# A change to a kernel

A Trainium2 kernel in Tile. Each change is traced through the code before it is run; then its result is given, and at the end why.

## The inputs

From the reference program:

~~~python
D_MODEL = 1024
BATCH = 1
SEQ = 1024
DEPTH = 2
N_EVEN = (DEPTH + 1) // 2
N_ODD = DEPTH // 2
DN_ALPHA = (2.0 * DEPTH) ** 0.25
DN_BETA = (8.0 * DEPTH) ** -0.25
RNN_WIDTH = D_MODEL // 2
RNN_HEADS = 8
RNN_HEAD_DIM = RNN_WIDTH // RNN_HEADS
CONV_WIDTH = 4
RG_C = 8.0
MLA_HEADS = 8
MLA_NOPE = 64
MLA_ROPE = 32
MLA_V = 64
MLA_Q_RANK = D_MODEL // 4
MLA_KV_RANK = D_MODEL // 8
MLA_WIDTH = MLA_HEADS * MLA_V
ROPE_THETA = 10000.0
Q_BLOCK = 128
AB_WIDTH = RNN_WIDTH + MLA_WIDTH
AB_IN = RNN_WIDTH + AB_WIDTH + MLA_Q_RANK + MLA_KV_RANK + MLA_ROPE
SSD_INNER = 2 * D_MODEL
SSD_HEAD_DIM = 64
SSD_HEADS = SSD_INNER // SSD_HEAD_DIM
SSD_GROUPS = 4
SSD_STATE = 128
SSD_CHUNK = 128
SSD_CONV_DIM = SSD_INNER + 2 * SSD_GROUPS * SSD_STATE
SSD_IN = SSD_INNER + SSD_CONV_DIM + SSD_HEADS
DEPTH_2 = 1
HEAD_DIM = 64
W_CONV = D_MODEL // 2
W_ATTN = D_MODEL - W_CONV
N_CONV_GROUPS = W_CONV // HEAD_DIM
N_ATTN_HEADS = W_ATTN // HEAD_DIM
CONV_K = 3
D_FF = 4 * D_MODEL
def setup_inputs(seed=0):
    out = dict(first_inputs(seed))
    for name, value in second_inputs(seed + 1).items():
        if name != "x":
            out[name + "_2"] = value
    return out
def setup_inputs(seed=0):
    import zlib
    import numpy as np
    out = dict(_drawn_inputs(seed))
    spreads = {}
    factors = {'ab_gate_a_b': 8.0,
     'ab_gate_x_b': 8.0,
     'mla_q_norm': 8.0,
     'mla_kv_norm': 8.0,
     'ssd_conv_b': 3.063,
     'g_ple_2': 39.678,
     'ab_conv_b': 2.729}
    for name, (base, spread) in spreads.items():
        noise = np.random.default_rng([zlib.crc32(name.encode()), seed]).standard_normal(out[name].shape)
        drawn = base * np.exp(spread * noise) if base else spread * noise
        out[name] = __import__('jax').numpy.asarray(drawn.astype(out[name].dtype))
    for name, factor in factors.items():
        out[name] = (out[name] * factor).astype(out[name].dtype)
    return out
~~~

## The kernel

This version passes the check below. Parts that the changes do not touch are left out, as marked.

~~~python
import math
from contextlib import ExitStack, contextmanager
import concourse.bass as bass
import concourse.tile as tile
from concourse import mybir
from concourse._compat import with_exitstack
F32 = mybir.dt.float32
F32R = mybir.dt.float32r
I32 = mybir.dt.int32
AF = mybir.ActivationFunctionType
A = mybir.AluOpType
AX = mybir.AxisListType
PSUM = bass.MemoryType.PSUM
T = 1024
D = 1024
# ... lines 16 to 22 stand in the diff
INV_FREQ = [
    1.0, 0.5623413324356079, 0.3162277638912201, 0.17782793939113617,
    0.10000000149011612, 0.05623412877321243, 0.0316227748990059, 0.017782794311642647,
# ... lines 26 to 29 left out
_VN = [("conv_w", 16), ("conv_b", 4), ("ga_b", 4), ("gx_b", 4), ("lam", 4), ("qn", 2), ("kvn", 1),
       ("ln1_g", 8), ("ln1_b", 8), ("sconv_w", 96), ("sconv_b", 24), ("dt_b", 1), ("a_log", 1),
# ... lines 32 to 38 left out
class K:
    def __init__(self, ctx, tc, d, taps, stop):
        self.tc, self.nc, self.d = tc, tc.nc, d
        self.ctx = ctx
        self.taps, self.stop = taps, stop
        nc = self.nc
        self.cp = ctx.enter_context(tc.tile_pool(name="cp", bufs=1))
        self.wp = ctx.enter_context(tc.tile_pool(name="wp", bufs=3))
# ... lines 47 to 53 stand in the diff
    @contextmanager
    def phase(self, ns, nh, nt=2, npv=0):
        self.ns, self.nh, self.nt, self.npv = ns, nh, nt, npv
        with ExitStack() as c:
            pool = lambda nm, **kw: c.enter_context(self.tc.tile_pool(name=self.nm(nm), bufs=1, reuse_waits="tile", **kw))
            self.ph = pool("ph")
            self.ap = pool("ap")
            self.pp = pool("pp", space=PSUM)
            yield
    def v(self, name, i=0, n=1):
        o, _ = VEC[name]
        return self.vec[:, o + i:o + i + n]
    def mark(self, s):
        MARKS.append((s, self.uid))
    def nm(self, s):
        self.uid += 1
        return f"{s}_{self.uid}"
    def tap(self, name, ap):
        if name in self.taps:
            self.nc.sync.dma_start(self.taps[name], ap)
    def P(self, nm, w=T):
        return self.ap.tile([128, w], F32, tag="P", bufs=self.ns, name=self.nm(nm))
    def R(self, nm):
        return self.ap.tile([128, T], F32R, tag="P", bufs=self.ns, name=self.nm(nm))
    def g(self):
        return self.pp.tile([128, T], F32, tag="g", bufs=2, name=self.nm("g"))
    def t1(self):
        return self.pp.tile([128, HN], F32, tag="t", bufs=self.nt, name=self.nm("t"))
    def u1(self):
        return self.pp.tile([128, HN], F32, tag="u", bufs=4 - self.nt - self.npv, name=self.nm("u"))
    @staticmethod
    def hs(t):
        return [t[:, 0:HN], t[:, HN:T]]
    def prs(self, hi, lo):
        return self.hs(hi), self.hs(lo)
# ... lines 89 to 98 left out
    def X(self):
        return [self.prs(hi, lo) for hi, lo in zip(self.XH, self.XL)]
    def weights(self, ap, kt):
        nc = self.nc
        out = []
        for c in range(0, kt, 4):
            n = min(4, kt - c) * 128
            raw = self.wp.tile([128, HN], F32, tag="wr", bufs=3, name=self.nm("wr"))
            hi = self.wp.tile([128, HN], F32R, tag="wh", bufs=3, name=self.nm("wh"))
            lo = self.wp.tile([128, HN], F32R, tag="wl", bufs=3, name=self.nm("wl"))
# ... lines 109 to 114 left out
    def mm3(self, ps, w, a, start, stop):
        nc = self.nc
        nc.tensor.matmul(ps, w[0], a[0], start=start, stop=False)
        nc.tensor.matmul(ps, w[0], a[1], start=False, stop=False)
        nc.tensor.matmul(ps, w[1], a[0], start=False, stop=stop)
# ... lines 120 to 123 left out
    def gemm_full(self, ap, act, kt=None):
        w = self.weights(ap, kt or len(act))
        ps = self.g()
        self.gemm2(ps, w, act)
        return ps
    def halves(self, ws, act):
        out = [self.P("hv") for w in ws]
        for n in range(2):
            for o, w in zip(out, ws):
                ps = self.t1()
                self.gemm(ps, self.weights(w, len(act)), act, n)
                self.nc.scalar.copy(o[:, n * HN:n * HN + HN], ps)
        return out
    def gemm2(self, ps, w, act):
        kt = len(w)
        for k in range(kt):
            for n in range(2):
                s = slice(n * HN, n * HN + HN)
                self.mm3(ps[:, s], w[k], (act[k][0][n], act[k][1][n]), k == 0, k == kt - 1)
    def lo(self, eng, out, src, hi):
        eng.tensor_tensor(out, src, hi.bitcast(F32), op=A.subtract)
    def consts(self):
        nc, cp, d = self.nc, self.cp, self.d
        self.ident = cp.tile([128, 128], F32, name="ident")
# ... lines 148 to 157 stand in the diff
        nc, n = self.nc, out.shape[0]
        nc.scalar.preload_act_table_set("natural_log_exp_and_others")
        nc.scalar.activation(out, ps, AF.Ln, scale=scale, bias=self.eps_ap(eps)[:n])
        nc.scalar.activation(out, out, AF.Exp, scale=-0.5, bias=self.eps_ap(math.log(times))[:n] if times != 1.0 else 0.0)
    def eps_ap(self, eps):
        if not hasattr(self, "_eps"):
            self._eps = {}
        if eps not in self._eps:
            t = self.cp.tile([128, 1], F32, name=self.nm("eps"))
# ... lines 167 to 169 left out
    def rope_tables(self):
        nc = self.nc
        R = slice(64, 128)
        pi = self.ap.tile([128, T], I32, tag="P", bufs=self.ns, name="pos_i")
# ... lines 174 to 177 left out
        nc.vector.tensor_copy(ang[R], pi[R])
        nc.vector.tensor_scalar(ang[R], ang[R], fc[R, 0:1], None, op0=A.mult)
        kk = self.P("kk")
        nc.vector.tensor_scalar(kk[R], ang[R], 0.15915494309189535, 12582912.0, op0=A.mult, op1=A.add)
        nc.vector.tensor_scalar(kk[R], kk[R], -12582912.0, None, op0=A.add)
        c1 = 6.28125
        r1 = 2 * math.pi - c1
        c2 = math.floor(r1 * 2 ** 17) / 2 ** 17
        c3 = r1 - c2
        for c in (c1, c2, c3):
            nc.vector.scalar_tensor_tensor(ang[R], kk[R], -c, ang[R], op0=A.mult, op1=A.add)
        nc.vector.tensor_scalar(ang[R], ang[R], math.pi - 1e-6, -math.pi + 1e-6, op0=A.min, op1=A.max)
        cs = self.cs = self.P("cs")
        nc.vector.scalar_tensor_tensor(ang[64:96], ang[64:96], -1.0, ang[64:96], op0=A.mult, op1=A.max)
        hp = self.ph.tile([128, 1], F32, name="hp")
# ... lines 193 to 260 stand in the diff
        hb = self.ph.tile([128, 8], F32, name="half_b")
        nc.vector.tensor_scalar(hb[:, 0:4], v("ga_b", 0, 4), 0.5, None, op0=A.mult)
        nc.vector.tensor_scalar(hb[:, 4:8], v("gx_b", 0, 4), 0.5, None, op0=A.mult)
        sp = self.ph.tile([128, 16], F32, name="sp")
# ... lines 265 to 268 left out
        nc.vector.tensor_tensor(sp[:, 0:4], sp[:, 0:4], sp[:, 8:12], op=A.add)
# ... lines 270 to 272 left out
        wgh, wgl = R("wgh"), R("wgl")
        nc.sync.dma_start(wg, self.d["w_gate"])
        nc.scalar.copy(wgh, wg)
        self.lo(nc.gpsimd, wgl, wg, wgh)
        ys, st = [], {}
        def conv(i):
            ps = self.gemm_full(wi[4 + i], X)
            xb = P("xb")
            nc.scalar.copy(xb, ps)
            xc = P("xc")
            nc.scalar.activation(xc, ps, AF.Identity, scale=v("conv_w", 12 + i), bias=v("conv_b", i))
            for k in range(3):
                s = 3 - k
                nc.vector.scalar_tensor_tensor(xc[:, s:], xb[:, :T - s], v("conv_w", 4 * k + i), xc[:, s:], op0=A.mult, op1=A.add)
            xch, xcl = R("xch"), R("xcl")
            nc.scalar.copy(xch, xc)
            self.lo(nc.gpsimd, xcl, xc, xch)
            st[i] = xc, xch, xcl
        def rec(i):
            xc, xch, xcl = st.pop(i)
            tg = [P("ta"), P("ti")]
            for j in range(2):
                c = (j * 4 + i) * 128
                w = [(wgh[:, c:c + 128], wgl[:, c:c + 128])]
                for n in range(2):
                    ps = self.t1()
                    self.gemm(ps, w, [self.prs(xch, xcl)], n)
                    nc.scalar.activation(tg[j][:, n * HN:n * HN + HN], ps, AF.Tanh, scale=0.5, bias=hb[:, 4 * j + i:4 * j + i + 1])
            ta, ti = tg
            nc.vector.scalar_tensor_tensor(ti, ti, 1.0, xc, op0=A.add, op1=A.mult)
            u, e = P("u"), P("e")
            nc.scalar.activation(u, ta, AF.Tanh, scale=sp[:, 4 + i:5 + i], bias=sp[:, 4 + i:5 + i])
            nc.scalar.activation(e, ta, AF.Exp, scale=sp[:, 8 + i:9 + i], bias=sp[:, 8 + i:9 + i])
            nc.vector.tensor_scalar(e, e, 0.5, 0.5, op0=A.mult, op1=A.add)
            nc.vector.scalar_tensor_tensor(ta, u, 1.0, e, op0=A.add, op1=A.mult)
            nc.vector.scalar_tensor_tensor(e, ta, 2.0, e, op0=A.subtract, op1=A.mult)
            nc.vector.scalar_tensor_tensor(ta, u, 1.0, e, op0=A.subtract, op1=A.mult)
# ... lines 310 to 324 stand in the diff
            ps = self.t1()
            for p in range(4):
                nc.tensor.transpose(ps[:, p * 128:p * 128 + 128], vf[p][:, kt * 128:kt * 128 + 128], self.ident)
            o = dst[kt].rearrange("p (h c d) -> p h c d", h=8, c=2)
            s = ps.rearrange("p (h d) -> p h d", h=8)
            nc.scalar.copy(o[:, :, 0, :], s)
            self.lo(nc.vector, o[:, :, 1, :], s, o[:, :, 0, :])
    def av(self, h, sb, Pn, V, PT, out):
        nc = self.nc
        if sb % 2 == 0:
            self.pv = self.u1() if not self.npv else self.pp.tile([128, HN], F32, tag="pv", bufs=self.npv, name=self.nm("pv"))
        pv = self.pv[:, sb % 2 * 256:sb % 2 * 256 + 256]
        nk = 2 * sb + 2
        for k0 in range(0, nk, 2):
            ps = self.t1()
            th, tl = PT[self.pt_i // 2 % 2]
            o = self.pt_i % 2 * HN
            self.pt_i += 1
            last = k0 + 2 == nk
            for j in range(2):
                for qi in range(2):
                    if last and j == 1 and qi == 0:
                        continue
                    c = j * 256 + qi * 128
                    nc.tensor.transpose(ps[:, c:c + 128], Pn[qi][:, (k0 + j) * 128:(k0 + j) * 128 + 128], self.ident)
            for x in [slice(0, 256), slice(384, 512)] if last else [slice(0, 512)]:
                y = slice(o + x.start, o + x.stop)
                nc.scalar.copy(th[:, y], ps[:, x])
                self.lo(nc.vector, tl[:, y], ps[:, x], th[:, y])
            for j in range(2):
                kt = k0 + j
                w = V[kt][:, h * 128:h * 128 + 128]
                c0 = 128 if kt == nk - 1 else 0
                s = slice(o + j * 256 + c0, o + j * 256 + 256)
                nc.tensor.matmul(pv[:, c0:256], w, th[:, s], start=kt == 0, stop=False)
                nc.tensor.matmul(pv[:, c0:256], w, tl[:, s], start=False, stop=kt == nk - 1)
        if sb % 2:
# ... lines 362 to 398 stand in the diff
            out = self.pair("pn", sb)
            for i, p_ in zip((2 * sb, 2 * sb + 1), out):
                W = 128 * (i + 1)
                ps = self.spsum(OPT['SA'], W)
                q = (qh[:, i * 128:i * 128 + 128], ql[:, i * 128:i * 128 + 128])
                for c in range(0, W, HN):
                    e = min(W, c + HN)
# ... lines 406 to 412 stand in the diff
                nc.scalar.activation(p_, ps[:, :W], AF.Exp, bias=m, accum_out=r)
                nc.vector.reciprocal(r, r)
                nc.gpsimd.tensor_tensor(p_, p_, r.to_broadcast([128, W]), op=A.mult)
# ... lines 416 to 440 stand in the diff
        ps = ps or self.t1()
        self.gemm(ps, w, act, n)
        nc.sync.dma_start(t[m][n], res[m * 128:m * 128 + 128, n * HN:n * HN + HN])
        nc.vector.scalar_tensor_tensor(t[m][n], t[m][n], alpha, ps, op0=A.mult, op1=A.add)
        if acc is not None:
            if m == 1:
                nc.vector.tensor_tensor(acc, t[0][n], t[1][n], op=A.add)
            elif m:
                nc.vector.tensor_tensor(acc, acc, t[m][n], op=A.add)
    def h(self, nm, dt=F32):
        return self.ap.tile([128, HN], dt, tag="H", bufs=self.nh, name=self.nm(nm))
    def layernorm(self, n, t, acc, gname, bname):
        nc, v = self.nc, self.v
        ps = self.u1()
        nc.tensor.matmul(ps, self.ones, acc, start=True, stop=True)
        a2 = self.h("a2")
        for m in range(8):
            nc.vector.scalar_tensor_tensor(t[m][n], ps, -1.0 / D, t[m][n], op0=A.mult, op1=A.add)
            if m == 0:
                nc.scalar.activation(a2, t[m][n], AF.Square)
            else:
                sq = self.h("sq")
                nc.scalar.activation(sq, t[m][n], AF.Square)
                nc.vector.tensor_tensor(a2, a2, sq, op=A.add)
        ps = self.u1()
        nc.tensor.matmul(ps, self.ones, a2, start=True, stop=True)
        self.rstd_from(a2, ps, 1.0 / D, 1e-5)
        for m in range(8):
            nc.vector.tensor_tensor(t[m][n], t[m][n], a2, op=A.mult)
            nc.scalar.activation(t[m][n], t[m][n], AF.Identity, scale=v(gname, m), bias=v(bname, m))
    def split_x(self, n, t):
        nc = self.nc
        s = slice(n * HN, n * HN + HN)
# ... lines 474 to 505 stand in the diff
        wi = d["wb_in"]
        mask01 = self.ph.tile([128, 128], F32, name="mask01")
        nc.sync.dma_start(mask01, d["mask01"])
        reset = P("reset")
        nc.sync.dma_start(reset[0:32], d["reset"])
        hw = self.ph.tile([128, 120], F32, name="hw")
        o = VEC["sconv_w"][0]
        nc.vector.tensor_scalar(hw, self.vec[:, o:o + 120], 0.5, None, op0=A.mult)
        first = self.halves([wi[m] for m in range(OPT['FB'])], X)
        ps = first.pop(0)
        H = slice(0, 32)
        dt, e, cs = P("dt"), P("e"), P("cs")
# ... lines 518 to 526 left out
        nc.vector.tensor_tensor_scan(cs[H], reset[H], e[H], 0.0, op0=A.mult, op1=A.add)
# ... lines 528 to 535 left out
        for j, src in enumerate((dt, w2, cs)):
# ... lines 537 to 615 left out
        def stage1(u, cpair):
# ... lines 617 to 654 left out
            for c in range(2):
# ... lines 656 to 661 left out
                hn = self.ph.tile([128, 256], F32, tag="hs", bufs=2, name=self.nm("hs"))
# ... lines 663 to 670 left out
                hl = self.ph.tile([128, 256], F32R, tag="hl", bufs=4, name=self.nm("hl"))
# ... lines 672 to 675 left out
        def stage2(u, cpair):
# ... lines 677 to 684 left out
            for c in range(2):
                if prev[c]:
                    hh, hl = prev[c]
# ... lines 688 to 723 left out
            sq = et
# ... lines 725 to 748 left out
        fill = {}
# ... lines 750 to 767 left out
        for j, (u, c) in enumerate(steps):
            last = c == 3 and u % 2
# ... lines 770 to 797 left out
    def finish_b(self):
# ... lines 799 to 801 left out
        for n in range(2):
# ... lines 803 to 805 left out
            for k in range(12, 16):
# ... lines 807 to 809 left out
                hi, lo = self.XH[k - 12][:, s], self.XL[k - 12][:, s]
                nc.scalar.copy(hi, y)
                self.lo(nc.gpsimd, lo, y, hi)
                if n == 0:
                    act.append(self.prs(self.XH[k - 12], self.XL[k - 12]))
        for n in range(2):
            s = slice(n * HN, n * HN + HN)
            acc = self.h("acc")
            for m in range(8):
                self.out_part(n, m, [self.d["wb_out"][i][:, 1024:2048] for i in range(8)], act, self.x1p, t, 1.0, acc)
            self.layernorm(n, t, acc, "ln2_g", "ln2_b")
            for m in range(8):
                nc.sync.dma_start(self.x2d[m * 128:m * 128 + 128, s], t[m][n])
                if f"x2_{m}" in self.taps:
                    nc.sync.dma_start(self.taps[f"x2_{m}"][:, s], t[m][n])
            self.rms_split(n, t, "g_mix")
    def rms_split(self, n, t, gname):
        nc, v = self.nc, self.v
        s = slice(n * HN, n * HN + HN)
        r = self.rms(n, t)
        for m in range(8):
            x = self.h("x")
            nc.vector.tensor_tensor(x, t[m][n], r, op=A.mult)
            nc.scalar.mul(self.XH[m][:, s], x, v(gname, m))
            nc.vector.scalar_tensor_tensor(self.XL[m][:, s], x, v(gname, m), self.XH[m][:, s].bitcast(F32), op0=A.mult, op1=A.subtract)
    def rms(self, n, t):
        nc = self.nc
        a2 = self.h("a2")
        for m in range(8):
            if m == 0:
                nc.scalar.activation(a2, t[m][n], AF.Square)
            else:
                sq = self.h("sq")
                nc.scalar.activation(sq, t[m][n], AF.Square)
                nc.vector.tensor_tensor(a2, a2, sq, op=A.add)
        ps = self.u1()
        nc.tensor.matmul(ps, self.ones, a2, start=True, stop=True)
        self.rstd_from(a2, ps, 1.0 / D, 1e-6)
        return a2
    def group_norm(self, y, gname):
        nc, v = self.nc, self.v
        ps = self.u1()
        for p in range(4):
            sq = self.h("sq")
            nc.scalar.activation(sq, y[p], AF.Square)
            nc.tensor.matmul(ps[0:8], self.sel[:, 8 * p:8 * p + 8], sq, start=p == 0, stop=p == 3)
        r = self.h("r8")
        self.rstd_from(r[0:8], ps[0:8], 1.0 / 64, 1e-6)
        for p in range(4):
            ps = self.u1()
            nc.tensor.matmul(ps, self.selT[:, 128 * p:128 * p + 128], r[0:8], start=True, stop=True)
            nc.vector.scalar_tensor_tensor(y[p], y[p], v(gname, p), ps, op0=A.mult, op1=A.mult)
    def split_h(self, y):
        hi, lo = self.h("hh", F32R), self.h("hl", F32R)
        self.nc.scalar.copy(hi, y)
        self.lo(self.nc.gpsimd, lo, y, hi)
        return hi, lo
# ... lines 867 to 871 left out
    def project_c(self):
        nc, v, P, R, d = self.nc, self.v, self.P, self.R, self.d
        X = self.X()
        wi = d["wc_in"]
# ... lines 876 to 896 left out
        vf = []
# ... lines 898 to 908 left out
        self.qkd = [[self.dp.tile([512, T], F32, name=f"{x}{y}d") for y in "hl"] for x in "qk"]
        for p in range(4):
            for x in range(2):
                ps = self.gemm_full(wi[16 + 4 * x + p], X)
                hi, lo = R("qh"), R("ql")
# ... lines 914 to 918 left out
    def attend_c(self):
        nc, v, P, R, d = self.nc, self.v, self.P, self.R, self.d
# ... lines 921 to 927 left out
        V = self.XH
        PT = [(self.XL[0], self.XL[1]), (self.XL[2], self.XL[3])]
        self.pt_i = 0
        kl = self.ph.tile([128, T], F32R, name="kl")
        y, st = {}, {}
        t = [[None, None] for m in range(8)]
        rows = lambda h: (slice(64 * (h % 2), 64 * (h % 2) + 64), slice(64 - 64 * (h % 2), 128 - 64 * (h % 2)))
        def load(half, h):
            a, b = rows(h)
            r = slice(64 * h, 64 * h + 64)
            qst, khh = self.XL[4 + h % 2], self.XL[6 + h % 2]
            (qh, ql), (kh, klo) = self.qkd
            q, k = slice(half * HN, half * HN + HN), slice(0, half * HN + HN)
            for dst, src, c in ((qst[a], qh, q), (khh[a], kh, k), (khh[b], kh, k), (qst[b], ql, q), (kl[a], klo, k)):
                nc.sync.dma_start(dst[:, c].bitcast(F32), src[r, c])
        def scores(h, sb):
# ... lines 944 to 946 left out
            for i, sg, kp in zip((2 * sb, 2 * sb + 1), out, self.pair("kp", sb)):
                W = 128 * (i + 1)
                ps = self.spsum(OPT['SC'], W)
                qc = slice(i * 128, i * 128 + 128)
                for c in range(0, W, HN):
                    e = min(W, c + HN)
                    last = e == W
# ... lines 954 to 966 left out
        def finish(h, sb):
            pr, j = divmod(h, 2)
            half = sb // 2
            if (half, pr) not in y:
                y[half, pr] = self.h("y")
            self.av(h, sb, st.pop((h, sb)), V, PT, y[half, pr][64 * j:64 * j + 64])
        act = [None] * 8
        def conv_act(n):
            for i in range(4):
                x = self.h("cv")
                nc.sync.dma_start(x, self.cvd[i * 128:i * 128 + 128, n * HN:n * HN + HN])
                hi, lo = self.split_h(x)
                act[i] = ([hi] * 2, [lo] * 2)
        def attn_act(n):
            ys = [y[n, p] for p in range(4)]
            self.group_norm(ys, "g_attn")
            for i in range(4):
                hi, lo = self.split_h(ys[i])
                act[4 + i] = ([hi] * 2, [lo] * 2)
# ... lines 986 to 1021 stand in the diff
        nch = 8
        def up(c):
            new = lambda nm: self.hs(self.R(nm)) if c % 2 else [self.h(nm, F32R), self.h(nm, F32R)]
            hid = [(new("hh"), new("hl")) for j in range(4)]
            def evac(j, halves, ps, q):
                nc.scalar.activation(q, ps, AF.Relu)
                nc.vector.scalar_tensor_tensor(q, ps, 0.0, q, op0=A.max, op1=A.mult)
                for i, n in enumerate(halves):
                    hi, lo = hid[j][0][n], hid[j][1][n]
                    nc.scalar.copy(hi, q[:, i * HN:i * HN + HN])
                    self.lo(nc.gpsimd, lo, q[:, i * HN:i * HN + HN], hi)
# ... lines 1033 to 1061 left out
    def phase_e(self, t, out):
        nc, v, P, R, d = self.nc, self.v, self.P, self.R, self.d
        X = self.X()
        p = []
        for k in range(2):
            raw, hi, lo = P("p"), R("ph"), R("pl")
# ... lines 1068 to 1071 left out
        for n in range(2):
            s = slice(n * HN, n * HN + HN)
            for m in range(8):
                w = self.weights(d["w_pg"][m], 8)
                w2 = self.weights(d["w_pp"][m], 2)
                pg, pp = self.t1(), self.g()[:, :HN]
                self.gemm(pg, w, X, n)
# ... lines 1079 to 1082 left out
                nc.vector.tensor_tensor(t[m][n], t[m][n], sg, op=A.add)
            r = self.rms(n, t)
            for m in range(8):
                nc.vector.tensor_tensor(t[m][n], t[m][n], r, op=A.mult)
# ... lines 1087 to 1096 stand in the diff
            self.phase_b()
            self.mark("ssd")
            self.finish_b()
            self.mark("out_b")
            self.project_c()
        self.mark("proj_c")
        with self.phase(OPT['NP'], OPT['NH'], OPT.get('TC',2), OPT.get('VC',0)):
            t = self.attend_c()
            self.mark("attn_c")
            self.phase_d(t)
            self.mark("mlp")
            self.phase_e(t, out)
        self.mark("ple")
def _cols(a):
    return a.reshape(-1, 128).T
# ... lines 1112 to 1114 left out
def _layout(i):
# ... lines 1116 to 1119 left out
    o["xT"] = a["x"][0].T
    o["pos"] = a["positions"].astype(np.int32).reshape(1, T)
    w = a["ab_w_in"][0]
    x_rnn, gate, c_q, c_kv, k_r = np.split(w, [512, 1536, 1792, 1920], axis=1)
# ... lines 1124 to 1193 left out
def tile_kernel(ctx, tc, d, out, taps=None):
# ... lines 1195 to 1208 left out
~~~

## The check

Each version is built for the chip and then run in the instruction-level simulator with its race detector on. The run must end, and the outputs must be finite and agree with the reference within bounds. A version can fail by a data race, a semaphore race, a deadlock, NaN or inf, wrong values, a read of memory that it has not written, or a refusal by the build. The simulator fills memory that was never written with NaN and refuses most reads of bytes that still belong to an earlier tile. Tile gives a tile its slot at its first write; tiles of one tag take their slots in the order in which the code first writes them, while other ready work may be reordered; a deadlock over slots is found when the kernel is built. The race detector takes semaphore waits and drains, with what follows from them, as order. Queue order serves between TensorE's matmuls and transposes, except in the row-tile case below; on another engine it does not order a compute instruction's write after an earlier compute instruction's read, whatever the distance. It also counts as data races, when nothing orders them, two engines on one PSUM bank and 32-partition quadrant, reads included; two matmuls from different row tiles of one tiling mode into one bank and quadrant; and two Pool instructions in which different Q7 cores both read or both write the same 16 partitions, the cores being counted from each operand's start partition. A wait on an engine's compute instruction covers its earlier compute instructions. Most reads of SBUF or PSUM bytes last written under another tensor's name are refused, padding included.

## Change 1, to the kernel above

~~~diff
--- before.py
+++ after.py
@@ -16,7 +16,7 @@
 HN = 512
 NEG = -1.0e30
 MARKS = []
-OPT = dict(DA=3, DC=3, NA=25, NB=23, HB=7, SA='t', SC='g', FB=4, NP=11, NH=34, TA=3, TC=3)
+OPT = dict(DA=3, DC=3, NA=25, PA=8, HA=34,  NB=23, HB=7, SA='t', SC='g', FB=4, NP=11, NH=34, TA=3, TC=3)
 ALPHA = 2.0 ** 0.5
 MLA_SCALE = 96.0 ** -0.5
 SB_SCALE = 64.0 ** -0.5
@@ -47,7 +47,6 @@
         self.dp = ctx.enter_context(tc.tile_pool(name="dp", bufs=1, space=bass.MemoryType.DRAM))
         cp = self.cp
         self.vec = cp.tile([128, NVEC], F32, name="vec")
-        nc.sync.dma_start(self.vec, d["vec"])
         self.XH = [cp.tile([128, T], F32R, name=f"XH{k}") for k in range(8)]
         self.XL = [cp.tile([128, T], F32R, name=f"XL{k}") for k in range(8)]
         self.uid = 0
@@ -148,10 +147,6 @@
         nc.sync.dma_start(self.ident, d["ident"])
         self.ident_r = cp.tile([128, 128], F32R, name="ident_r")
         nc.vector.tensor_copy(self.ident_r, self.ident)
-        m = self.P("m_raw")
-        nc.sync.dma_start(m[:, :128], d["mask_le"])
-        self.mask_le = self.ph.tile([128, 128], F32R, name="mask_le")
-        nc.vector.tensor_copy(self.mask_le, m[:, :128])
         self.ones = cp.tile([128, 128], F32, name="ones")
         nc.vector.memset(self.ones, 1.0)
     def rstd_from(self, out, ps, scale, eps, times=1.0):
@@ -193,68 +188,124 @@
         nc.vector.memset(hp, math.pi / 2)
         nc.scalar.activation(cs[64:96], ang[64:96], AF.Sin, scale=-1.0, bias=hp[64:96])
         nc.scalar.activation(cs[96:128], ang[96:128], AF.Sin, scale=fc[96:128, 1:2])
-    def phase_a(self):
-        nc, v, P, R = self.nc, self.v, self.P, self.R
-        X = self.X()
-        for k in range(8):
+    def start(self, wi):
+        nc, P, R = self.nc, self.P, self.R
+        ps = [self.hs(self.g()), self.hs(self.g()), [self.t1(), self.t1()], [self.u1(), self.u1()]]
+        w = [(P("wr"), R("wh"), R("wl")) for m in range(4)]
+        def wload(m, c):
+            s = slice(c * HN, c * HN + HN)
+            raw, hi, lo = (x[:, s] for x in w[m])
+            nc.sync.dma_start(raw, wi[m][:, s])
+            nc.scalar.copy(hi, raw)
+            self.lo(nc.gpsimd, lo, raw, hi)
+        def xload(k):
             raw = P("xr")
             nc.sync.dma_start(raw, self.d["xT"][k * 128:k * 128 + 128, :])
             nc.scalar.copy(self.XH[k], raw)
             self.lo(nc.vector, self.XL[k], raw, self.XH[k])
-        self.consts()
-        self.rope_tables()
+        wload(0, 0)
+        xload(0)
+        for m in range(1, 4):
+            wload(m, 0)
+        for k in range(1, 4):
+            xload(k)
+        for m in range(4):
+            wload(m, 1)
+        for k in range(4, 8):
+            xload(k)
+        X = self.X()
+        for k in range(8):
+            c = slice(k * 128, k * 128 + 128)
+            for m in range(4):
+                for n in range(2):
+                    self.mm3(ps[m][n], (w[m][1][:, c], w[m][2][:, c]), (X[k][0][n], X[k][1][n]), k == 0, k == 7)
+        return ps
+    def phase_a(self):
+        nc, v, P, R, d = self.nc, self.v, self.P, self.R, self.d
+        wi = d["wa_in"]
+        ps = self.start(wi)
+        X = self.X()
         cq = [(R("cqh"), R("cql")) for i in range(2)]
         ckv = (R("ckvh"), R("ckvl"))
-        RQ = self.ap.tile([128, T], F32, tag="P", bufs=self.ns, name="RQ")
-        RKV = self.ap.tile([128, T], F32, tag="P", bufs=self.ns, name="RKV")
-        wi = self.d["wa_in"]
-        def normed(ms, outs, gname, rst, inv_n, times=1.0):
+        RQ, RKV = P("RQ"), P("RKV")
+        def normed(src, outs, gname, rst, inv_n, times=1.0):
             acc = None
-            for i, m in enumerate(ms):
-                ps = self.gemm_full(wi[m], X)
+            for i, p in enumerate(src):
                 hi, lo = outs[i]
-                nc.scalar.mul(hi, ps, v(gname, i))
-                nc.vector.scalar_tensor_tensor(lo, ps, v(gname, i), hi.bitcast(F32), op0=A.mult, op1=A.subtract)
                 sq = P("sq")
-                nc.scalar.activation(sq, ps, AF.Square)
+                for n in range(2):
+                    s = slice(n * HN, n * HN + HN)
+                    nc.scalar.mul(hi[:, s], p[n], v(gname, i))
+                    nc.vector.scalar_tensor_tensor(lo[:, s], p[n], v(gname, i), hi[:, s].bitcast(F32), op0=A.mult, op1=A.subtract)
+                    nc.scalar.activation(sq[:, s], p[n], AF.Square)
                 if acc is not None:
                     nc.vector.tensor_tensor(sq, sq, acc, op=A.add)
                 acc = sq
-            ps = self.g()
             for n in range(2):
                 s = slice(n * HN, n * HN + HN)
-                nc.tensor.matmul(ps[:, s], self.ones, acc[:, s], start=True, stop=True)
-            self.rstd_from(rst, ps, inv_n, 1e-6, times)
-        normed([0, 1], cq, "qn", RQ, 1.0 / 256, MLA_SCALE)
-        normed([2], [ckv], "kvn", RKV, 1.0 / 128)
-        KH = [R("KH") for i in range(2)]
-        KL = [R("KL") for i in range(2)]
-        ps = self.gemm_full(wi[3], X)
-        kr = P("kr")
-        nc.vector.tensor_tensor(kr[64:128], ps[64:128], self.cs[64:128], op=A.mult)
+                ps = self.t1()
+                nc.tensor.matmul(ps, self.ones, acc[:, s], start=True, stop=True)
+                self.rstd_from(rst[:, s], ps, inv_n, 1e-6, times)
+        nc.sync.dma_start(self.vec, d["vec"])
+        self.consts()
+        normed(ps[:2], cq, "qn", RQ, 1.0 / 256, MLA_SCALE)
+        normed(ps[2:3], [ckv], "kvn", RKV, 1.0 / 128)
+        self.rope_tables()
+        kr, krh, krl = P("kr"), R("krh"), R("krl")
+        for n in range(2):
+            s = slice(n * HN, n * HN + HN)
+            nc.vector.tensor_tensor(kr[64:128, s], ps[3][n][64:128], self.cs[64:128, s], op=A.mult)
         nc.vector.tensor_tensor(kr[64:96], kr[64:96], kr[96:128], op=A.add)
-        for i in range(2):
-            for r in (slice(64, 96), slice(96, 128)):
-                nc.scalar.copy(KH[i][r], kr[64:96])
-                self.lo(nc.vector, KL[i][r], kr[64:96], KH[i][r])
+        nc.scalar.copy(krh[64:96], kr[64:96])
+        self.lo(nc.vector, krl[64:96], kr[64:96], krh[64:96])
+        self.krd = [self.dp.tile([32, T], F32, name=f"kr{y}d") for y in "hl"]
+        for dst, src in zip(self.krd, (krh, krl)):
+            nc.sync.dma_start(dst, src[64:96].bitcast(F32))
         nc.vector.tensor_tensor(RQ[64:128], RQ[64:128], self.cs[64:128], op=A.mult)
-        y, last = self.rglru(X)
+        conv, rec, ys = self.rglru(X)
+        conv(0)
+        conv(1)
+        kvp = [self.prs(*ckv)]
+        vf = []
+        for p in range(4):
+            ps = self.gemm_full(d["wv"][p], kvp)
+            t = P("vf")
+            nc.vector.tensor_tensor(t, ps, RKV, op=A.mult)
+            vf.append(t)
+        self.qd = [self.dp.tile([1024, T], F32, name=f"q{y}d") for y in "hl"]
+        self.kd = [self.dp.tile([512, T], F32, name=f"k{y}d") for y in "hl"]
+        def spill(ps, f, dst, k):
+            x, hi, lo = P("x"), R("hi"), R("lo")
+            nc.vector.tensor_tensor(x, ps, f, op=A.mult)
+            nc.scalar.copy(hi, x)
+            self.lo(nc.vector if k % 2 else nc.gpsimd, lo, x, hi)
+            for a, b in zip(dst, (hi, lo)):
+                nc.sync.dma_start(a[k * 128:k * 128 + 128, :], b.bitcast(F32))
+        cqp = [self.prs(*c) for c in cq]
+        for h in range(8):
+            if h % 2 == 0:
+                spill(self.gemm_full(d["wk"][h // 2], kvp), RKV, self.kd, h // 2)
+            spill(self.gemm_full(d["wuq"][h], cqp), RQ, self.qd, h)
+        conv(2)
+        rec(0)
+        conv(3)
+        rec(1)
         self.ya = self.dp.tile([512, T], F32, name="ya")
         self.gd = self.dp.tile([512, T], F32, name="gd")
         for i in [4, 5, 6, 7, 0, 1, 2, 3]:
-            if i == 6:
-                last()
+            if i in (5, 7):
+                rec(2 + i // 7)
             ps = self.gemm_full(wi[8 + i], X)
             tg = P("tg")
             nc.scalar.activation(tg, ps, AF.Tanh, scale=0.5)
             nc.vector.scalar_tensor_tensor(tg, tg, 1.0, ps, op0=A.add, op1=A.mult)
             if i < 4:
-                nc.vector.scalar_tensor_tensor(y[i], y[i], 0.5, tg, op0=A.mult, op1=A.mult)
-                nc.sync.dma_start(self.ya[i * 128:i * 128 + 128, :], y[i])
+                y = ys[i]
+                nc.vector.scalar_tensor_tensor(y, y, 0.5, tg, op0=A.mult, op1=A.mult)
+                nc.sync.dma_start(self.ya[i * 128:i * 128 + 128, :], y)
             else:
                 nc.sync.dma_start(self.gd[i * 128 - 512:i * 128 - 384, :], tg)
-        self.mark("proj_a")
-        return self.mla(cq, ckv, RQ, RKV, KH, KL)
+        self.transposed_v(vf, self.XH)
     def rglru(self, X):
         nc, v, P, R, cp = self.nc, self.v, self.P, self.R, self.cp
         wi = self.d["wa_in"]
@@ -310,15 +361,9 @@
             nc.scalar.activation(u, u, AF.Sqrt)
             nc.vector.tensor_tensor(u, u, e, op=A.mult)
             nc.vector.scalar_tensor_tensor(u, u, -1.0, ti, op0=A.mult, op1=A.mult)
-            y = P("yr")
-            nc.vector.tensor_tensor_scan(y, ta, u, 0.0, op0=A.mult, op1=A.add)
-            self.tap(f"y_rnn{i}", y)
-            ys.append(y)
-        for i in range(4):
-            conv(i)
-            if i:
-                rec(i - 1)
-        return ys, lambda: rec(3)
+            nc.vector.tensor_tensor_scan(ti, ta, u, 0.0, op0=A.mult, op1=A.add)
+            ys.append(ti)
+        return conv, rec, ys
     def transposed_v(self, vf, dst):
         nc = self.nc
         for kt in range(8):
@@ -362,37 +407,29 @@
             tmp = self.ph.tile([64, HN], F32, tag="av", bufs=2, name=self.nm("avt"))
             nc.scalar.copy(tmp, self.pv[64:128])
             nc.vector.tensor_tensor(out, self.pv[0:64], tmp, op=A.add)
-    def mla(self, cq, ckv, RQ, RKV, KH, KL):
-        nc, P, cp = self.nc, self.P, self.cp
+    def attend_a(self):
+        nc, P, d = self.nc, self.P, self.d
         V = self.XH
         PT = [(self.XL[0], self.XL[1]), (self.XL[2], self.XL[3])]
+        self.pt_i = 0
+        m = P("m_raw")
+        nc.sync.dma_start(m[:, :128], d["mask_le"])
+        mask_le = self.ph.tile([128, 128], F32R, name="mask_le")
+        nc.vector.tensor_copy(mask_le, m[:, :128])
         QH, QL = self.XL[4:6], self.XL[6:8]
-        self.pt_i = 0
-        vf = []
-        for p in range(4):
-            ps = self.gemm_full(self.d["wv"][p], [self.prs(*ckv)])
-            t = P("vf")
-            nc.vector.tensor_tensor(t, ps, RKV, op=A.mult)
-            vf.append(t)
-        self.transposed_v(vf, V)
-        ys, kfs, st = [], {}, {}
-        def qk(h):
-            pr, j = divmod(h, 2)
+        KH, KL = [[self.ph.tile([128, T], F32R, name=f"K{y}{i}") for i in range(2)] for y in "HL"]
+        for b in range(2):
+            for r in (slice(64, 96), slice(96, 128)):
+                for dst, src in zip((KH[b], KL[b]), self.krd):
+                    nc.sync.dma_start(dst[r].bitcast(F32), src)
+        y, st = {}, {}
+        t = [[None, None] for m in range(8)]
+        def load(half, h):
             b = h % 2
-            if j == 0:
-                ps = self.gemm_full(self.d["wk"][pr], [self.prs(*ckv)])
-                kfs[pr] = P("kf")
-                nc.vector.tensor_tensor(kfs[pr], ps, RKV, op=A.mult)
-                ys.append(P("s_t"))
-            kf = kfs[pr]
-            ps = self.gemm_full(self.d["wuq"][h], [self.prs(*c) for c in cq])
-            qf = P("qf")
-            nc.vector.tensor_tensor(qf, ps, RQ, op=A.mult)
-            qh, ql, kh, kl = QH[b], QL[b], KH[b], KL[b]
-            nc.scalar.copy(qh, qf)
-            self.lo(nc.gpsimd, ql, qf, qh)
-            nc.scalar.copy(kh[0:64], kf[64 * j:64 * j + 64])
-            self.lo(nc.vector if j else nc.gpsimd, kl[0:64], kf[64 * j:64 * j + 64], kh[0:64])
+            q, k = slice(half * HN, half * HN + HN), slice(0, half * HN + HN)
+            for x in range(2):
+                nc.sync.dma_start((QH, QL)[x][b][:, q].bitcast(F32), self.qd[x][h * 128:h * 128 + 128, q])
+                nc.sync.dma_start((KH, KL)[x][b][0:64, k].bitcast(F32), self.kd[x][h * 64:h * 64 + 64, k])
         def scores(h, sb):
             b = h % 2
             qh, ql, kh, kl = QH[b], QL[b], KH[b], KL[b]
@@ -406,7 +443,7 @@
                     last = e == W
                     self.mm3(ps[:, c:e], q, (kh[:, c:e], kl[:, c:e]), True, not last)
                     if last:
-                        nc.tensor.matmul(ps[:, W - 128:W], self.ident_r, self.mask_le, start=False, stop=True)
+                        nc.tensor.matmul(ps[:, W - 128:W], self.ident_r, mask_le, start=False, stop=True)
                 s_ = self.ph.tile([128, 2], F32, tag="st", bufs=8, name=self.nm("st"))
                 m, r = s_[:, 0:1], s_[:, 1:2]
                 nc.vector.reduce_max(m, ps[:, :W], axis=AX.X, negate=True)
@@ -416,25 +453,40 @@
             st[h, sb] = out
         def finish(h, sb):
             pr, j = divmod(h, 2)
-            y = ys[pr]
-            self.av(h, sb, st.pop((h, sb)), V, PT, y[64 * j:64 * j + 64, sb // 2 * HN:sb // 2 * HN + HN])
-            if j == 1 and sb == 3:
-                gate = P("gate")
-                nc.sync.dma_start(gate, self.gd[pr * 128:pr * 128 + 128, :])
-                nc.vector.scalar_tensor_tensor(y, y, 0.5, gate, op0=A.mult, op1=A.mult)
-        qk(0)
-        todo = []
-        for h in range(8):
-            for sb in range(4):
-                scores(h, sb)
-                if sb == 1 and h < 7:
-                    qk(h + 1)
-                todo.append((h, sb))
-                if len(todo) > OPT['DA']:
-                    finish(*todo.pop(0))
-        for x in todo:
-            finish(*x)
-        return ys
+            half = sb // 2
+            if (half, pr) not in y:
+                y[half, pr] = self.h("y")
+            self.av(h, sb, st.pop((h, sb)), V, PT, y[half, pr][64 * j:64 * j + 64])
+        act = [None] * 8
+        def rnn_act(n):
+            for i in range(4):
+                x = self.h("ya")
+                nc.sync.dma_start(x, self.ya[i * 128:i * 128 + 128, n * HN:n * HN + HN])
+                hi, lo = self.split_h(x)
+                act[i] = ([hi] * 2, [lo] * 2)
+        def attn_act(n):
+            for i in range(4):
+                x, g = y[n, i], self.h("gt")
+                nc.sync.dma_start(g, self.gd[i * 128:i * 128 + 128, n * HN:n * HN + HN])
+                nc.vector.scalar_tensor_tensor(x, x, 0.5, g, op0=A.mult, op1=A.mult)
+                hi, lo = self.split_h(x)
+                act[4 + i] = ([hi] * 2, [lo] * 2)
+        accs = []
+        def out_m(n, m):
+            t[m][n] = self.h("t")
+            if m == 0:
+                accs.append(self.h("acc"))
+            self.out_part(n, m, d["wa_out"], act, d["xT"], t, ALPHA, accs[n], ps=self.u1() if n == 0 else self.t1())
+        self.attend(load, scores, finish, rnn_act, attn_act, out_m, OPT['DA'])
+        self.x1d = self.dp.tile([D, T], F32, name="x1d")
+        for n in range(2):
+            s = slice(n * HN, n * HN + HN)
+            self.layernorm(n, t, accs[n], "ln1_g", "ln1_b")
+            self.split_x(n, t)
+            for m in range(8):
+                nc.sync.dma_start(self.x1d[m * 128:m * 128 + 128, s], t[m][n])
+                if f"x1_{m}" in self.taps:
+                    nc.sync.dma_start(self.taps[f"x1_{m}"][:, s], t[m][n])
     def out_part(self, n, m, wd, act, res, t, alpha, acc=None, ps=None):
         nc = self.nc
         w = self.weights(wd[m], len(act))
@@ -474,32 +526,6 @@
         for m in range(8):
             nc.scalar.copy(self.XH[m][:, s], t[m][n])
             self.lo(nc.vector, self.XL[m][:, s], t[m][n], self.XH[m][:, s])
-    def finish_a(self, y):
-        nc = self.nc
-        act = []
-        for i in range(8):
-            if i < 4:
-                x = self.P("yr")
-                nc.sync.dma_start(x, self.ya[i * 128:i * 128 + 128, :])
-            else:
-                x = y[i - 4]
-            yh, yl = (self.R("yh"), self.R("yl")) if i < 4 else (self.XH[i], self.XL[i])
-            nc.scalar.copy(yh, x)
-            self.lo(nc.vector if i >= 4 else nc.gpsimd, yl, x, yh)
-            act.append(self.prs(yh, yl))
-        self.x1d = self.dp.tile([D, T], F32, name="x1d")
-        t = [self.hs(self.P("t")) for m in range(8)]
-        for n in range(2):
-            s = slice(n * HN, n * HN + HN)
-            acc = self.h("acc")
-            for m in range(8):
-                self.out_part(n, m, self.d["wa_out"], act, self.d["xT"], t, ALPHA, acc)
-            self.layernorm(n, t, acc, "ln1_g", "ln1_b")
-            self.split_x(n, t)
-            for m in range(8):
-                nc.sync.dma_start(self.x1d[m * 128:m * 128 + 128, s], t[m][n])
-                if f"x1_{m}" in self.taps:
-                    nc.sync.dma_start(self.taps[f"x1_{m}"][:, s], t[m][n])
     def phase_b(self):
         nc, v, P, R, cp, d = self.nc, self.v, self.P, self.R, self.cp, self.d
         X = self.X()
@@ -986,36 +1012,35 @@
         def out_m(n, m):
             t[m][n] = self.h("t")
             self.out_part(n, m, d["wc_out"], act, self.x2d, t, 1.0, ps=self.u1() if n == 0 else self.t1())
-        seq = [(h, sb) for half in range(2) for h in range(8) for sb in (2 * half, 2 * half + 1)]
-        todo = []
-        fill = [lambda m=m: out_m(0, m) for m in range(8)]
-        load(0, 0)
-        for i, (h, sb) in enumerate(seq):
-            scores(h, sb)
-            if sb % 2 == 0 and i + 2 < len(seq):
-                h2, sb2 = seq[i + 2]
-                load(sb2 // 2, h2)
-            todo.append((h, sb))
-            if len(todo) > OPT['DC']:
-                x = todo.pop(0)
-                finish(*x)
-                if x == (5, 1):
-                    conv_act(0)
-                if x == (7, 1):
-                    attn_act(0)
-                elif x[1] > 1 and fill and (x[1] == 3 or OPT.get("ff")):
-                    fill.pop(0)()
-        for x in todo:
-            finish(*x)
-        for f in fill:
-            f()
-        conv_act(1)
-        attn_act(1)
-        for m in range(8):
-            out_m(1, m)
+        self.attend(load, scores, finish, conv_act, attn_act, out_m, OPT['DC'])
         for n in range(2):
             self.rms_split(n, t, "g_mlp")
         return t
+    def attend(self, load, scores, finish, act0, act1, out_m, dist):
+        seq = [(h, sb) for half in range(2) for h in range(8) for sb in (2 * half, 2 * half + 1)]
+        todo, m = [], 0
+        load(0, 0)
+        for i, x in enumerate(seq + [None] * dist):
+            if x:
+                scores(*x)
+                todo.append(x)
+                if x[1] % 2 == 0 and i + 2 < len(seq):
+                    load(seq[i + 2][1] // 2, seq[i + 2][0])
+            if i < dist:
+                continue
+            x = todo.pop(0)
+            finish(*x)
+            if x == (5, 1):
+                act0(0)
+            elif x == (7, 1):
+                act1(0)
+            elif x[1] == 3 and m < 8:
+                out_m(0, m)
+                m += 1
+        act0(1)
+        act1(1)
+        for m in range(8):
+            out_m(1, m)
     def phase_d(self, t):
         nc, d, P = self.nc, self.d, self.P
         X = self.X()
@@ -1087,10 +1112,11 @@
                 nc.scalar.mul(t[m][n], t[m][n], v("g_fin", m))
                 nc.sync.dma_start(out[m * 128:m * 128 + 128, s], t[m][n])
     def run(self, out):
-        with self.phase(OPT['NA'], 7, OPT.get('TA',2), OPT.get('VA',0)):
-            y = self.phase_a()
-            self.mark("mla")
-            self.finish_a(y)
+        with self.phase(OPT['NA'], 0):
+            self.phase_a()
+        self.mark("proj_a")
+        with self.phase(OPT['PA'], OPT['HA'], OPT['TA']):
+            self.attend_a()
         self.mark("out_a")
         self.x2d = self.dp.tile([D, T], F32, name="x2d")
         with self.phase(OPT['NB'], OPT['HB']):
~~~

### Trace

**Step 1. Hunks in order.**
- `OPT` gains `PA=8` and `HA=34`.
- The `self.vec` DMA moves out of `__init__` into `phase_a`; `mask_le` moves from `consts` to `attend_a`.
- New `start`: eight k-tiles by four weight blocks, accumulated in tags `g`, `t` and `u`; SBUF tag `P`.
- `phase_a` is rewritten: `normed` works on ready PSUM, its sums go through `t1()`, and Q, K and the rope rows go to DRAM `qd`, `kd`, `krd`.
- `rglru` returns `conv, rec, ys`; the scan writes into `ti`.
- `mla` becomes `attend_a`: K tiles in `ph`, loads from DRAM, `H` tiles for results; `finish_a` is folded in.
- `attend` is factored out for both attentions.
- `run` opens `phase(25, 0)` and then `phase(8, 34, 3)`.

**Step 2. PSUM in `start`.** The first phase has `nt=2`, `npv=0`. Tag `g` has 2 slots of two banks, `t` has 2 slots of one bank, and `u` has 4-2-0 = 2 of one bank. That is 4+2+2 = 8 banks, all of PSUM. `ps` takes g,g then `[t1, t1]` then `[u1, u1]`, so every slot of every tag is held when `start` returns. Each group has its own bank; `k == 0` starts it and `k == 7` stops it, so no group's start clears another group's bits.

**Step 3. Moved `vec` and `consts`.** Does anything read `vec` before its DMA? `start` reads only `raw`, `hi`, `lo`, `XH`, `XL`. The first `v(...)` is in `normed`, after `nc.sync.dma_start(self.vec, d["vec"])`. `ones` is set by `memset` in `consts`, also before `normed`. This closes.

**Step 4. `normed(ps[:2], cq, ...)`.** Trip i=0 reads the two halves of the first `g` tile and writes cqh0, cql0 and `sq`. Trip i=1 does the same with the second `g` tile. Then for n=0: `ps = self.t1()` and `nc.tensor.matmul(ps, self.ones, acc[:, s], ...)`. This is the third `t` tile of the phase, and there are two slots. It needs the first `t` tile, `ps[2][0]`, to be released.

Who reads `ps[2][0]`? Only the next call, `normed(ps[2:3], [ckv], ...)`: `nc.scalar.mul(hi[:, s], p[n], ...)`, the `lo` subtraction and the `Square`. In code order these follow the ones-matmul.

**Step 5. Can reordering rescue it?** The ckv reads do not depend on the data of the first call, so other ready work could in principle run ahead of the stalled matmul. Their outputs must be checked, though. `hi` is ckvh from `R("ckvh")`, tag `P`. `lo` is ckvl, also tag `P`, and so is `sq`.

First writes of tag `P` in code order from here are: cqh0, cql0, sq, cqh1, cql1, sq, then RQ, then ckvh, ckvl, sq, RKV. RQ is first written by `self.rstd_from(rst[:, s], ps, ...)`, where `nc.scalar.activation(out, ps, AF.Ln, ...)` writes `RQ[:, 0:512]`. That reads the third `t` tile.

Tile gives slots at the first write, and tiles of one tag are first written in code order. So ckvh cannot be first written before RQ. The chain is:
- the RQ first write waits for the ones-matmul (data);
- the ones-matmul waits for the slot of `ps[2][0]`;
- `ps[2][0]` is released only after `scalar.mul` into ckvh[:, 0:512] and its two sibling reads;
- that `scalar.mul` is the first write of ckvh, which comes after the first write of RQ in tag `P`.

This closes into a cycle.

**Step 6. Is the order of RQ set by the `tile()` call?** `RQ, RKV = P("RQ"), P("RKV")` comes before `normed`, but the slot is taken at the first write, so the early call changes nothing. Free slots in `P` (25) do not help either, because the cycle rests on the order within the tag and not on a shortage in `P`. Could the second `t` slot serve? It is `ps[2][1]`, read in the same second call (n=1), after ckvh's first write. No other `t` tile exists. The old code did not meet this: each `normed` used `g()` after its own projections had been evacuated.

**Step 7. The rest of `phase_a`.** `ps[3]` in `u` is read in the `kr` lines, and nothing printed asks for a `u` tile before that. The next `g()` is in `conv(0)`, after both `g` tiles are read. For `P`, the late peak is cq 4, ckv 2, RQ and RKV 2, wgh/wgl 2, two convs 6, vf 4, spill 3: 23 of 25. `rec(2 + i // 7)` gives rec(2) at i=5 and rec(3) at i=7, so `ys[3]` exists before i=3 comes last. `transposed_v` overwrites `XH` after the last `gemm_full(..., X)`.

**Step 8. `attend_a`.** `krd` rows 0:32 are written before both loads of `KH[b][64:96]` and `[96:128]`; `qd` and `kd` are written for all h. In `attend` with dist 3 there are 35 trips: trip 3 finishes (0,0), and trip 34 finishes (7,3). `out_m(0, m)` runs at the eight finishes with sb=3, so m goes 0..7. The `u` tag has 4-3-0 = 1 slot; `pv` holds it over an even/odd sb pair and has been copied out before `out_m` asks. `H` peaks at act 16 + t 16 + acc 2 = 34, which equals `HA`; the `y` tiles are dead by then. Nothing fails here on the printed lines.

**Step 9. Weighing.** The one fault found is the cycle of step 5, between two slots of `t` and the first-write order of `P`. It does not depend on the schedule, and it is met while slots are being allocated, before any simulation. The forecast is a deadlock found at the build. The remaining doubt is whether the order within tag `P` binds while slots are still free.

Verdict before the run: it deadlocks (chance of passing: 16 in 100).

### Result

The version deadlocked.

~~~text
DeadlockException: Deadlock detected!
Tile t_40_385 (needed by I-386, InstMatmult from kernel.py::247) is waiting for a slot of tag 't' of pool 'pp_3' (bufs=2); all of that tag's slots are held by t_6_91, t_7_92.
Tile wh_94_656 (needed by I-659, InstTensorCopy from kernel.py::109) is waiting for a slot of tag 'wh' of pool 'wp' (bufs=3); all of that tag's slots are held by wh_79_611, wh_84_626, wh_89_641.
Tile wr_112_722 (needed by I-725, InstDMACopy from kernel.py::108) is waiting for a slot of tag 'wr' of pool 'wp' (bufs=3); all of that tag's slots are held by wr_105_695, wr_93_655, wr_98_674.
If the tiles on a line above must be live at the same time, raise bufs= for their tag or give some of them another tag.
  line 1231, in kernel: with tile.TileContext(nc, schedule_with_timeline_sim=True) as tc:
~~~

## Trying a fix

Step 5 names this cycle. Tile `t_40_385`, wanted by the `InstMatmult` I-386, is the ones-matmul output of the first `normed`; holders `t_6_91` and `t_7_92` are `ps[2]`. A repair must give the sums already evacuated banks: a `g` tile, as before the change.

~~~diff
--- before.py
+++ after.py
@@ -242,9 +242,9 @@
                     nc.vector.tensor_tensor(sq, sq, acc, op=A.add)
                 acc = sq
+            ps = self.g()
             for n in range(2):
                 s = slice(n * HN, n * HN + HN)
-                ps = self.t1()
-                nc.tensor.matmul(ps, self.ones, acc[:, s], start=True, stop=True)
-                self.rstd_from(rst[:, s], ps, inv_n, 1e-6, times)
+                nc.tensor.matmul(ps[:, s], self.ones, acc[:, s], start=True, stop=True)
+            self.rstd_from(rst, ps, inv_n, 1e-6, times)
         nc.sync.dma_start(self.vec, d["vec"])
         self.consts()
~~~

The first sum takes the slot of `ps[0]`, whose readers write cqh0, cql0 and `sq`, all ahead of `RQ` in tag `P`, so no wait points forward. The second takes the other `g` slot, and `conv(0)` follows. PSUM stays at eight banks. The risk lies in what the build had not reached: `attend_a` fills `H` with exactly 34 tiles. They appear to fit. Chance of passing: 83 in 100.

The patched version passed the check.

The pass confirms that the cycle is gone and that the build and the simulated run get through `attend_a`; the patched version was not run on a chip. The patch cures the fault for the check. It gives up the sums by half through `t1()`: `rstd_from` works on a whole `g` tile, and `conv(0)` needs a slot that a sum has held. The forecast's "must" is too strict for a `g` tile: by the printed lines, calling `normed` on `ps[2:3]` first would also place the reads of `ps[2]` ahead of every sum; that order was not run.

## Why change 1 failed

The check's text gives the deciding rule: Tile gives a slot at the first write, and tiles of one tag are first written in the order of the code. A wait for a slot therefore closes a cycle when a read that would free it first writes a tile that stands, in that tile's own tag, behind a tile whose first write needs the waiting step's result, and no other slot of the tag waited for can come free. Here `ckvh` stands in tag `P` behind `RQ`, which is written from the ones-matmul's sum. Before the change, `ps = self.g()` protected these lines: each sum took a `g` slot after its own projections, and the reads that free such a slot all stood ahead of the sum.

On a chip. The build stops while the instructions are being ordered, so no program exists and nothing reaches a chip.

The trace in hindsight. Steps 4 and 5 decided it, and the message confirms the waiting tile and both holders. Recounted: 4+2+2 = 8 banks in step 2, 35 trips and a peak of 34 `H` tiles in step 8. The doubt left in step 9 is settled: the build did stop, and the message lists no full `P` tag, which fits an order within the tag and not a shortage of slots. The failing build never got past the places of steps 7 and 8; the patched version ran through them and passed, so no second fault lay behind the first for this check. The count of 23 in step 7 rests partly on `rglru` lines left out.

To carry over. When a change holds several PSUM accumulators open and drains them in turn, check whether a drain step asks for a slot of a tag whose holders are read only later. Check also whether those later reads first write a tile queued, in its own tag, behind a tile whose first write needs the waiting step's result.
